# A change to a kernel

A Trainium2 kernel in raw Bass. Each change is traced through the code before it is run; then its result is given, and at the end why.

## The inputs

From the reference program:

~~~python
D_MODEL = 1024
BATCH = 1
SEQ = 256
DEPTH = 2
N_MIXERS = 4
D_FF = 2816
MEM_LEN = 256
X_HEADS = 4
X_HEAD_DIM = 128
X_WIDTH = X_HEADS * X_HEAD_DIM
POOL_WINDOWS = (2, 4, 8, 16)
POOL_GROUPS = len(POOL_WINDOWS)
POOL_GROUP_DIM = D_MODEL // POOL_GROUPS
DIFF_HEAD_DIM = 64
DIFF_HEADS = D_MODEL // (2 * DIFF_HEAD_DIM)
DIFF_QK = DIFF_HEADS * 2 * DIFF_HEAD_DIM
DIFF_V = DIFF_HEADS * 2 * DIFF_HEAD_DIM
Q_BLOCK = 128
MLSTM_HEADS = 4
MLSTM_HEAD_DIM = D_MODEL // MLSTM_HEADS
MLSTM_CONV = 4
MLSTM_CHUNK = 64
GLA_HEADS = 4
GLA_KEY_DIM = D_MODEL // 2 // GLA_HEADS
GLA_VALUE_DIM = D_MODEL // GLA_HEADS
GLA_GATE_RANK = 16
GLA_TAU = 16.0
GLA_CHUNK = 64
NORM_EPS = 1e-6
SUBLN_EPS = 1e-5
POOL_IN = D_MODEL + X_WIDTH
DIFF_IN = 2 * DIFF_QK + DIFF_V + X_WIDTH
MLSTM_IN = 4 * D_MODEL + 2 * MLSTM_HEADS + X_WIDTH
GLA_IN = 2 * GLA_HEADS * GLA_KEY_DIM + 2 * D_MODEL + GLA_GATE_RANK + X_WIDTH
MIX_OUT = D_MODEL + X_WIDTH
DEPTH_2 = 1
N_MEM = 256
NEG_INF = -1e30
def setup_inputs(seed=0):
    out = dict(first_inputs(seed))
    for name, value in second_inputs(seed + 1).items():
        if name != "x":
            out[name + "_2"] = value
    return out
def setup_inputs(seed=0):
    import zlib
    import numpy as np
    out = dict(_drawn_inputs(seed))
    spreads = {}
    factors = {'mem_norm_g': 5.274, 'diff_norm_g': 3.784}
    for name, (base, spread) in spreads.items():
        noise = np.random.default_rng([zlib.crc32(name.encode()), seed]).standard_normal(out[name].shape)
        drawn = base * np.exp(spread * noise) if base else spread * noise
        out[name] = __import__('jax').numpy.asarray(drawn.astype(out[name].dtype))
    for name, factor in factors.items():
        out[name] = (out[name] * factor).astype(out[name].dtype)
    return out
~~~

## The kernel

This version passes the check below. Parts that the changes do not touch are left out, as marked.

~~~python
import math
from contextlib import ExitStack
import numpy as np
import concourse.bass as bass
from concourse import mybir
F32 = mybir.dt.float32
F32R = mybir.dt.float32r
ALU = mybir.AluOpType
ACT = mybir.ActivationFunctionType
AX = mybir.AxisListType
P = 128
D = 1024
S = 256
KT = D // P
# ... lines 15 to 19 left out
RING = 3
# ... lines 21 to 31 left out
GAIN = {name: KT * n for n, name in enumerate(GAINS)}
DIFF_G = KT * len(GAINS)
N_VECS = DIFF_G + 1
TABLES = {}
# ... lines 36 to 42 left out
def tables():
    t = np.zeros((P, N_TABLES), np.float32)
    def put(name, a):
        at, width = TABLES[name]
# ... lines 47 to 83 left out
class Plan:
# ... lines 85 to 91 left out
        self.x_turned = 0
        self.mixed = 0
        self.tile_at = {}
        self.stat = 0
# ... lines 96 to 99 left out
        self.y_copied = 0
# ... lines 101 to 106 left out
        self.mem = 0
        self.hn = 0
    def add(self, kind, **k):
        k["kind"] = kind
        self.items.append(k)
        return k
# ... lines 113 to 126 left out
    def statistic(self, of, slot):
        self.add("stat", n=self.stat, of=of, slot=slot)
        self.stat += 1
# ... lines 130 to 138 left out
        it = self.add("prep", gain=gain, resid=resid, first=self.acts, acts_free=self.acts_users,
                      x_new=self.x_new, y=self.y, y_chunk=self.y_chunk, x_turned=self.x_turned, n=self.stat,
                      double=double, wait=wait)
# ... lines 142 to 210 left out
    def project(self, source, col, dest, at, of="x"):
# ... lines 212 to 215 left out
    def project_tokens(self, source, col, dest, at, of="x"):
        for k_half in range(2):
            self.chunk("rows_half", (*source, "half", (k_half, col)), e=self.e, k_half=k_half, dest=dest, at=at,
                       of=of, acts=self.acts if of == "x" else self.mem, free=self.bank_free(2))
# ... lines 220 to 306 left out
        self.pl, self.units, self.which = pl, units, which
        self.squared = self.normed = self.split = 0
# ... lines 309 to 324 left out
def make_plan():
    pl = Plan()
# ... lines 327 to 331 left out
        pl.draining = True
        for step in steps:
            assert step() != "blocked"
        pl.draining = False
# ... lines 336 to 363 left out
    pl.draining = True
    while next(ticks, "end") != "end":
        pass
    pl.draining = False
# ... lines 368 to 376 left out
        pl.tile_at[t] = pl.mixed
# ... lines 378 to 414 left out
    pl.ffn("ffn_w_up", "ffn_w_down", (1, 1), [
        lambda: pl.add("load_mem2_tok", c=pl.c),
        lambda: mem_stat(1),
        lambda: pl.spread("mem")])
    pl.prep("both", 0.5, pl.last_down, double=True)
    w = ("w_in_2", 0)
    moba = [unit_of(h, shape=CAUSAL, table="mask", scale=64 ** -0.5, q=("q", h // 2), k=("k", h // 2),
                    rows=(64 * (h % 2), 64 * (h % 2) + 64), v=("v", 64 * h), v_width=64, out="mix",
                    tile=h // 2, out_row=64 * (h % 2)) for h in range(8)]
    ret = [unit_of(h, shape=CAUSAL, table="decay", scale=1.0, q=("k", 4 + h // 2), k=("k", 6 + h // 2),
                   rows=(64 * (h % 2), 64 * (h % 2) + 64), v=("v", 512 + h * P), out="obuf") for h in range(4)]
    ticks = pl.ticks(moba[0:4] + ret + moba[4:8])
    norms = HeadNorms(pl, ret, "ret")
    pl.project(w, 0, "q", 0)
    pl.spread("x")
    pl.project(w, 512, "k", 0)
    pl.rope("q", 0, "moba", pl.read - 1)
    pl.project(w, 1536, "k", 4)
    pl.rope("k", 0, "moba", pl.read - 1)
    pl.ready(moba[0:4])
    pl.project(w, 1792, "k", 6)
    pl.rope("k", 4, "ret", pl.read - 1)
# ... lines 437 to 447 left out
    pl.add("gate_silu", read=pl.read - 1, at=0)
# ... lines 449 to 451 left out
    pl.add("gate_silu", read=pl.read - 1, at=2)
# ... lines 453 to 499 left out
def lay_out_chunk(inputs, source, out):
    name, idx, how, at = source
# ... lines 502 to 509 left out
        out.reshape(P, 4, 512)[...] = v.transpose(1, 0, 2)
    elif how == "cols":
        v = w.reshape(KT, P, -1)[:, :, at:at + COLS].transpose(1, 0, 2)
        out.reshape(P, KT, COLS)[...] = v
    elif how == "rows":
        v = w[2 * P * at:2 * P * (at + 1)].reshape(2, P, D).transpose(1, 0, 2)
        out.reshape(P, 2, D)[...] = v
    else:
        out.reshape(P, 8, COLS)[...] = w.reshape(8, P, COLS).transpose(1, 0, 2)
def build(nc, A, plan):
    items = plan.items
    N = plan.c
    assert len(plan.chunks) == N
    with ExitStack() as ctx:
        def sb(name, shape, dt=F32):
            return ctx.enter_context(nc.sbuf_tensor(name, shape, dt))
        def sem(name):
            return ctx.enter_context(nc.semaphore(name))
        raw = sb("raw", [P, RAW, CHUNK])
        w_hi = sb("w_hi", [P, RING, CHUNK], F32R)
        w_lo = sb("w_lo", [P, RING, CHUNK], F32R)
        x = sb("x_res", [P, 2, D])
        acts_h = sb("acts_h", [P, KT, S], F32R)
        acts_l = sb("acts_l", [P, KT, S], F32R)
        mix_h = sb("mix_h", [P, 12, S], F32R)
        mix_l = sb("mix_l", [P, 12, S], F32R)
        mem_k = sb("mem_k", [P, KT, S])
        mem_v = sb("mem_v", [P, 2, D])
        work = sb("work", [P, 3 * KT * S])
        obuf = sb("obuf", [P, KT, S])
        sq = sb("sq", [P, KT, S])
        four = sb("four", [P, 4, 512])
# ... lines 542 to 548 stand in the diff
        both_g = sb("both_g", [P, KT])
        tabs = sb("tabs", [P, N_TABLES])
        q_t = work[:, 0:KT * S].rearrange("p (k t) -> p k t", t=S)
        k_t = work[:, KT * S:2 * KT * S].rearrange("p (k t) -> p k t", t=S)
# ... lines 553 to 556 left out
        mem_tok = v_t
# ... lines 558 to 562 left out
        dests = {"q": q_t, "k": k_t, "xq": xq, "rg": xq, "mem_k": mem_k[:]}
        tok_dests = {"v": v_t, "mem_v": mem_v[:]}
        mem_sources = {"mem": k_t, "mem2": obuf[:]}
        mem_base = {"mem": MEM_TILE, "mem2": 4}
# ... lines 567 to 569 left out
        rotated = sq[:, 4:6, :]
        unread = [sq[:, 2 * b:2 * b + 2, :].rearrange("p a b -> p (a b)") for b in range(4)]
        p_slots = [four[:, 0, :], four[:, 1, :], sq[:, 6:8, :].rearrange("p a b -> p (a b)")]
        pt_slots = [four[:, 2, :], four[:, 3, :]]
        gate_s = four[:, 0, :].rearrange("p (t f) -> p t f", t=2)
        mid_tok = [four[:, 1 + n, :].rearrange("p (t f) -> p t f", t=2) for n in range(2)]
# ... lines 576 to 581 stand in the diff
        lam_prod = masked[:, 1, 0:128].rearrange("p (a b) -> p a b", a=2)
        def table(name):
            at, width = TABLES[name]
            return tabs[:, at:at + width]
        def gain_col(name, kt):
            if name == "both":
                return both_g[:, kt:kt + 1]
            at = GAIN[name] + kt
            return vecs[:, at:at + 1]
        eps_col = {0: table("eps")[:, 0:1], 1: table("eps")[:, 1:2]}
        ident, ones = table("ident"), table("ones")
        acc_bank = [ctx.enter_context(nc.psum_tensor(f"acc{b}", [P, 512], F32)) for b in range(4)]
        prod_bank = [ctx.enter_context(nc.psum_tensor(f"prod{b}", [P, 512], F32)) for b in range(2)]
        aux = ctx.enter_context(nc.psum_tensor("aux", [P, 512], F32))
        o_bank = ctx.enter_context(nc.psum_tensor("o_bank", [P, 2, S], F32))
        acc = [b[:] for b in acc_bank]
        prod_flat = [b[:] for b in prod_bank]
        prod = [b[:].rearrange("p (a b) -> p a b", a=2) for b in prod_bank]
        score = acc[0:2]
        p_turned = acc[2:4]
# ... lines 602 to 606 left out
        lam_loaded = sem("lam_loaded")
        mem_loaded = sem("mem_loaded")
        mem_tok_loaded = sem("mem_tok_loaded")
        gain_row_loaded = sem("gain_row_loaded")
        hi_done = sem("hi_done")
        lo_done = sem("lo_done")
        chunk_used = sem("chunk_used")
# ... lines 614 to 622 left out
        x_turned = sem("x_turned")
        acts_hi = sem("acts_hi")
        acts_lo = sem("acts_lo")
        mem_hi = sem("mem_hi")
        mem_lo = sem("mem_lo")
        y_squared = sem("y_squared")
# ... lines 629 to 636 stand in the diff
        score_done = sem("score_done")
        decayed = sem("decayed")
        max_done = sem("max_done")
# ... lines 640 to 657 left out
        by_name = {"acts_lo": acts_lo, "y_copied": y_copied, "exp_done": exp_done, "decayed": decayed,
# ... lines 659 to 678 left out
        def _(sp):
            weights = A["weights"]
            sp.dma_start(vecs[:], A["vecs"]).then_inc(vecs_loaded, 16)
            sp.dma_start(q_t[:, 0:4], A["x_t"][:, 0:4]).then_inc(xt_loaded[0], 16)
            sp.dma_start(raw[:, 0], weights[0]).then_inc(raw_loaded[0], 16)
            sp.dma_start(q_t[:, 4:8], A["x_t"][:, 4:8]).then_inc(xt_loaded[1], 16)
            sp.dma_start(raw[:, 1], weights[1]).then_inc(raw_loaded[1], 16)
            sp.dma_start(x[:], A["x"]).then_inc(x_loaded, 16)
            sp.dma_start(tabs[:], A["tabs"]).then_inc(tabs_loaded, 16)
# ... lines 688 to 698 left out
            for b in range(4):
                t, cols = piece(b)
                sp.wait_ge(x_new, first + b + 1)
                sp.dma_start(A["out"][:, t, cols], x[:, t, cols]).then_inc(stored, 16)
# ... lines 703 to 716 stand in the diff
                    pool.wait_ge(mixed, it["mixed"])
                    pool.dma_start(obuf[:], A["mem2_t"]).then_inc(mem_loaded, 16)
                elif kind == "second_squares":
                    pool.wait_ge(xf_done, 4)
                    pool.dma_start(grow[:], A["gain_rows"][1]).then_inc(gain_row_loaded, 16)
                elif kind == "post_sums" and it["row"] < 3:
                    pool.wait_ge(y_copied, it["y_copied"] + 4)
                    pool.dma_start(grow[:], A["gain_rows"][it["row"] + 1]).then_inc(gain_row_loaded, 16)
        @block.tensor
        def _(pe):
            seen = {"x": 0, "mem": 0, "mem2": 0}
            pending = []
            def column_passes(out, slot, a, moving_hi, moving_lo, first, last):
                wh, wl = w_hi[:, slot, a:a + P], w_lo[:, slot, a:a + P]
# ... lines 731 to 733 left out
            def token_passes(out, slot, a, still_hi, still_lo, first, last):
                wh, wl = w_hi[:, slot, a:a + 512], w_lo[:, slot, a:a + 512]
# ... lines 736 to 763 left out
            def columns_chunk(it):
                ready, hi, lo, base = operand(it["of"])
                slot, bank = it["c"] % RING, prod[it["e"] % 2]
# ... lines 767 to 776 left out
                mm.then_inc(chunk_used, 1)
            def tokens_chunk(it):
                of = it["of"]
                ready, hi, lo, base = operand(of)
                slot, k_half = it["c"] % RING, it["k_half"]
# ... lines 782 to 797 left out
                mm.then_inc(chunk_used, 1)
            def down_chunk(it):
                slot = it["c"] % RING
                for b in range(4):
# ... lines 802 to 807 left out
                    if b == 3:
                        mm.then_inc(chunk_used, 1)
# ... lines 810 to 819 left out
            def group_chunk(it):
                pe.wait_ge(acts_lo, it["acts"])
                for g in range(4):
# ... lines 823 to 831 left out
                    mm.then_inc(group_done if g < 3 else chunk_used, 1)
# ... lines 833 to 901 left out
            for it in items:
# ... lines 903 to 936 left out
                elif kind == "spread":
                    pe.wait_ge(rstd_done, it["stat"])
# ... lines 939 to 945 left out
                elif kind == "rope":
                    pe.wait_ge(prod_read, it["read"])
                    reader(pe, it["aux_reader"])
                    pe.matmul(aux[:], table("perm_" + it["which"]),
                              dests[it["dest"]][:, it["at"]:it["at"] + 2, :].rearrange("p a b -> p (a b)"),
# ... lines 951 to 957 left out
        def _(act):
            state = {"split": 0, "target": RING}
            def split(c):
                act.wait_ge(raw_loaded[c % RAW], 16 * (c // RAW + 1))
                if c >= RING:
                    act.wait_ge(chunk_used, c - RING + 1)
                act.copy(w_hi[:, c % RING], raw[:, c % RAW]).then_inc(hi_done, 1)
            def flush(upto=None):
                upto = state["target"] if upto is None else upto
                while state["split"] < min(upto, N):
                    split(state["split"])
                    state["split"] += 1
            def square(source, b):
                t, cols = piece(b)
                return act.activation(unread[b], source, ACT.Square, accum_out=ss[:, t, b // 2:b // 2 + 1])
            def acts_pair(it, bank):
                act.wait_ge(x_turned, it["x_turned"] + bank + 1)
                for i in range(2):
                    kt = 2 * bank + i
                    act.activation(acts_h[:, kt], acc[bank][:, i * S:(i + 1) * S], ACT.Copy,
                                   scale=gain_col(it["gain"], kt)).then_inc(acts_hi, 1)
            act.wait_ge(vecs_loaded, 16)
            for it in items:
                kind = it["kind"]
                if kind in ("up", "cols", "rows_half", "down", "group"):
                    flush()
                    if kind == "up" and it["k_half"]:
                        act.wait_ge(rstd_done, it["stat"])
                        for t in range(2):
                            if t:
                                act.wait_ge(chunk_used, it["c"] + 1)
# ... lines 989 to 993 left out
                            act.activation(gate_s[:, t], prod_flat[(it["e"] + t) % 2][:, 0:S], ACT.Silu,
                                           scale=rstd["x"][:, t:t + 1]).then_inc(silu_done, 1)
                    elif kind == "group":
                        for g in range(4):
                            if g < 3:
                                act.wait_ge(group_done, g + 1)
                            else:
                                act.wait_ge(chunk_used, it["c"] + 1)
                            for half in range(2):
                                act.activation(mix_h[:, 2 * g + half], prod[(it["e"] + g) % 2][:, half], ACT.Copy,
                                               scale=gain_col("pool_scale", 2 * g + half)).then_inc(mix_hi, 1)
                    state["target"] = it["c"] + 1 + RING
# ... lines 1006 to 1010 left out
                elif kind == "first_prep":
                    for kt in range(KT):
                        act.wait_ge(xt_loaded[kt // 4], 16)
                        act.activation(acts_h[:, kt], q_t[:, kt], ACT.Copy, scale=gain_col(it["gain"], kt)
                                       ).then_inc(acts_hi, 1)
                        if kt == 3:
                            flush(1)
                    flush(2)
                    act.wait_ge(x_loaded, 16)
                    for b in range(4):
                        t, cols = piece(b)
                        ins = square(x[:, t, cols], b)
                    ins.then_inc(squared, 1)
                    act.wait_ge(tabs_loaded, 16)
                elif kind == "prep":
                    flush(state["target"] - 1)
                    act.wait_ge(chunk_used, it["acts_free"])
                    act.wait_ge(acts_lo, it["first"])
                    for b in (0, 1):
                        act.wait_ge(x_new, it["x_new"] + b + 1)
                        t, cols = piece(b)
                        square(x[:, t, cols], b)
                    acts_pair(it, 0)
                    acts_pair(it, 1)
                    for b in (2, 3):
                        act.wait_ge(x_new, it["x_new"] + b + 1)
                        t, cols = piece(b)
                        ins = square(x[:, t, cols], b)
                    ins.then_inc(squared, 1)
                    acts_pair(it, 2)
                    acts_pair(it, 3)
                elif kind == "second_squares":
                    for b in range(4):
                        act.wait_ge(xf_done, b + 1)
                        t, cols = piece(b)
                        ins = square(x[:, t, cols], b)
                    ins.then_inc(squared, 1)
                elif kind == "post_sums":
                    flush(state["target"] - 1)
                    for b in range(4):
                        if b < 3:
                            act.wait_ge(acc_done, it["y"] + b - 2)
                        else:
                            act.wait_ge(chunk_used, it["y_chunk"])
                        square(acc[b], b).then_inc(y_squared, 1)
                elif kind == "mem_squares":
                    act.wait_ge(mem_tok_loaded, 16 * (it["which"] + 1))
                    for b in range(4):
                        t, cols = piece(b)
                        ins = square(mem_tok[:, t, cols], b)
                    ins.then_inc(squared, 1)
                elif kind == "mem_prep":
                    act.wait_ge(mem_loaded, 16 if it["source"] == "mem" else 32)
                    if it["users"]:
                        act.wait_ge(chunk_used, it["users"])
# ... lines 1066 to 1074 stand in the diff
                elif kind == "tick":
                    if it["T"] and it["T"][0]["table"] != "decay":
                        unit, j = it["T"]
# ... lines 1078 to 1084 left out
                    if it["S"] and it["S"][0]["table"] != "decay":
# ... lines 1086 to 1089 left out
                        for t, (at, width) in enumerate(unit["shape"]):
                            ins = act.activation(p_slots[j % 3][:, at:at + width], src[:, at:at + width], ACT.Exp,
                                                 bias=small[:, j % 3, 2 + t:3 + t], scale=unit["scale"],
                                                 accum_out=small[:, j % 3, 4 + t:5 + t])
                        ins.then_inc(exp_done, 1)
# ... lines 1095 to 1104 left out
                elif kind == "pool_split":
                    act.wait_ge(chunk_used, it["acts_free"])
# ... lines 1107 to 1110 left out
                elif kind == "head_squares":
# ... lines 1112 to 1114 left out
                    act.activation(hn_sq, obuf[:, 2 * pair:2 * pair + 2], ACT.Square).then_inc(hn_squared, 1)
                elif kind == "head_norm":
                    act.wait_ge(aux_done, it["aux"] + 1)
                    act.activation(hn_root.rearrange("p a b -> p (a b)"), aux[:], ACT.Sqrt,
                                   bias=eps_col[1 if it["which"] == "diff" else 0],
                                   scale=1.0 / P).then_inc(hn_rooted, 1)
# ... lines 1121 to 1125 left out
                elif kind == "gate_silu":
                    act.wait_ge(prod_read, it["read"])
                    act.activation(xq[:, it["at"]:it["at"] + 2], xq[:, it["at"]:it["at"] + 2],
                                   ACT.Silu).then_inc(gated, 1)
                elif kind == "lambda":
                    act.wait_ge(lam_part, 1)
# ... lines 1132 to 1138 stand in the diff
                                  ALU.subtract).then_inc(lo_done, 1)
            def flush(upto=None):
                upto = state["target"] if upto is None else upto
                while state["split"] < min(upto, N):
                    split(state["split"])
                    state["split"] += 1
            def own(ins):
# ... lines 1146 to 1156 stand in the diff
                    kt = 2 * bank + i
                    dve.scalar_tensor_tensor(out=acts_l[:, kt], in0=acc[bank][:, i * S:(i + 1) * S],
                                             scalar=gain_col(it["gain"], kt), in1=acts_h[:, kt].bitcast(F32),
                                             op0=ALU.mult, op1=ALU.subtract).then_inc(acts_lo, 1)
            def add_piece(it, b):
                t, cols = piece(b)
                if it["resid"] == "post":
                    dve.scalar_tensor_tensor(out=x[:, t, cols], in0=ybuf[:, t, cols], scalar=rstd["y"][:, t:t + 1],
                                             in1=x[:, t, cols], op0=ALU.mult, op1=ALU.add).then_inc(x_new, 1)
# ... lines 1166 to 1168 left out
                else:
                    dve.wait_ge(chunk_used, it["y_chunk"])
                dve.scalar_tensor_tensor(out=x[:, t, cols], in0=acc[b], scalar=it["resid"], in1=x[:, t, cols],
                                         op0=ALU.mult, op1=ALU.add).then_inc(x_new, 1)
            def weights(it):
# ... lines 1174 to 1176 left out
                if unit["table"] == "decay":
# ... lines 1178 to 1181 left out
                    dve.tensor_tensor(p[:, S:S + P], score[j % 2][:, S:S + P], d[:, 0:P],
                                      ALU.mult).then_inc(decayed, 1)
                else:
                    dve.wait_ge(exp_done, unit["max_n"][comp])
                    own(dve.reciprocal(small[:, j % 3, 6:8], small[:, j % 3, 4:6]))
                    if comp == 0:
                        for t, (at, width) in enumerate(unit["shape"]):
                            ins = dve.tensor_scalar(p[:, at:at + width], p[:, at:at + width],
                                                    small[:, j % 3, 6 + t:7 + t], None, ALU.mult)
                        if last:
                            ins.then_inc(weights_done, 1)
                        else:
                            own(ins)
                    else:
                        own(dve.tensor_scalar(small[:, j % 3, 6:8], small[:, j % 3, 6:8], lam[:, 8:9], None,
                                              ALU.mult))
                        for t, (at, width) in enumerate(unit["shape"]):
                            ins = dve.scalar_tensor_tensor(
# ... lines 1200 to 1202 left out
                        ins.then_inc(weights_done, 1)
            def tick(it):
                if it["S"] and it["S"][0]["table"] != "decay":
# ... lines 1206 to 1213 left out
                    for t, (at, width) in enumerate(unit["shape"]):
                        ins = dve.tensor_reduce(small[:, j % 3, t:t + 1], src[:, at:at + width], AX.X, ALU.max,
                                                negate=True)
                    own(ins)
                    dve.tensor_scalar(small[:, j % 3, 2:4], small[:, j % 3, 0:2], unit["scale"], None,
                                      ALU.mult).then_inc(max_done, 1)
                if it["V"] and it["V"][0]["out"] == "mix":
# ... lines 1221 to 1223 left out
                    for n in range(unit["out_tiles"]):
                        ins = dve.tensor_tensor(mix_l[r0:r1, unit["tile"] + n], o_bank[r0:r1, n],
                                                mix_h[r0:r1, unit["tile"] + n].bitcast(F32), ALU.subtract)
                        ins.then_inc(mixed, 1)
            dve.wait_ge(vecs_loaded, 16)
            own(dve.tensor_tensor(both_g[:], vecs[:, GAIN["final_norm_g"]:GAIN["final_norm_g"] + KT],
                                  vecs[:, GAIN["g_pre_mix"]:GAIN["g_pre_mix"] + KT], ALU.mult))
            for it in items:
                kind = it["kind"]
                if kind in ("up", "cols", "rows_half", "down", "group"):
                    flush()
# ... lines 1235 to 1240 stand in the diff
                                dve.wait_ge(aux_done, it["turned"])
                            dve.scalar_tensor_tensor(
                                out=mid_tok[m % 2][:, t], in0=prod_flat[(it["e"] + t) % 2][:, S:2 * S],
# ... lines 1244 to 1249 stand in the diff
                            else:
                                dve.wait_ge(half_done, it["half"])
                            dve.tensor_scalar(tok_dests[it["dest"]][:, t, it["at"]:it["at"] + 512],
                                              prod_flat[(it["e"] + t) % 2],
                                              rstd["x" if it["of"] == "x" else "mem"][:, t:t + 1], None,
                                              ALU.mult).then_inc(prod_read, 1)
                    elif kind == "cols":
                        dve.wait_ge(rb_done, it["rb"])
                        dve.wait_ge(chunk_used, c + 1)
                        if it["dest"] == "u":
                            out = padded[:, it["at"]:it["at"] + 2, PAD:PAD + S]
                        else:
                            out = dests[it["dest"]][:, it["at"]:it["at"] + 2]
                        dve.tensor_tensor(out, prod[it["e"] % 2],
                                          bcast(rb_of["x" if it["of"] == "x" else "mem"], 2),
                                          ALU.mult).then_inc(prod_read, 1)
                    elif kind == "group":
                        for g in range(4):
                            for half in range(2):
                                tile = 2 * g + half
                                dve.wait_ge(mix_hi, it["mix_hi"] + 2 * g + 2)
                                dve.scalar_tensor_tensor(
                                    out=mix_l[:, tile], in0=prod[(it["e"] + g) % 2][:, half],
                                    scalar=gain_col("pool_scale", tile), in1=mix_h[:, tile].bitcast(F32),
                                    op0=ALU.mult, op1=ALU.subtract).then_inc(mixed, 1)
                    state["target"] = c + 1 + RING
# ... lines 1276 to 1282 left out
                elif kind == "first_prep":
                    for kt in range(KT):
                        dve.wait_ge(acts_hi, kt + 1)
                        dve.scalar_tensor_tensor(out=acts_l[:, kt], in0=q_t[:, kt], scalar=gain_col(it["gain"], kt),
                                                 in1=acts_h[:, kt].bitcast(F32), op0=ALU.mult, op1=ALU.subtract
                                                 ).then_inc(acts_lo, 1)
                        if kt == 3:
                            flush(1)
# ... lines 1291 to 1296 stand in the diff
                        lo_pair(it, 1)
                    else:
                        for b in range(3):
                            add_piece(it, b)
                        lo_pair(it, 0)
# ... lines 1302 to 1308 stand in the diff
                    dve.wait_ge(gain_row_loaded, 16)
                    dve.wait_ge(x_turned, it["x_turned"])
                    for b in range(4):
                        t, cols = piece(b)
                        dve.tensor_tensor(x[:, t, cols], x[:, t, cols], grow[:, cols], ALU.mult).then_inc(xf_done, 1)
                elif kind == "post_sums":
                    dve.wait_ge(gain_row_loaded, 16 * (it["row"] + 1))
                    for b in range(4):
                        t, cols = piece(b)
                        dve.wait_ge(y_squared, it["y_copied"] + b + 1)
                        dve.tensor_tensor(ybuf[:, t, cols], acc[b], grow[:, cols], ALU.mult).then_inc(y_copied, 1)
                elif kind == "mem_prep":
                    for n, (kt, tile) in enumerate(zip(it["kts"], it["tiles"])):
                        dve.wait_ge(mem_hi, it["first"] + n + 1)
                        dve.scalar_tensor_tensor(out=mix_l[:, tile], in0=mem_sources[it["source"]][:, kt],
# ... lines 1324 to 1349 stand in the diff
                                                 scalar=rstd["y"][:, t:t + 1], in1=x[:, t, cols], op0=ALU.mult,
                                                 op1=ALU.add).then_inc(x_new, 1)
                elif kind == "lambda":
                    dve.wait_ge(lam_loaded, 16)
                    own(dve.tensor_tensor(lam_prod, lamb[:, :, 0], lamb[:, :, 1], ALU.mult))
                    dve.tensor_reduce(lam[:, 0:2], lam_prod, AX.X, ALU.add).then_inc(lam_part, 1)
                    dve.wait_ge(lam_part, 2)
                    own(dve.tensor_tensor(lam[:, 4:5], lam[:, 3:4], lam[:, 2:3], ALU.subtract))
                    own(dve.tensor_scalar(lam[:, 8:9], lam[:, 4:5], -LAM_INIT, None, ALU.add))
                    own(dve.tensor_scalar(lam[:, 9:10], vecs[:, DIFF_G:DIFF_G + 1], 1.0 - LAM_INIT, None,
                                          ALU.mult))
# ... lines 1361 to 1364 left out
                elif kind == "rope":
                    dve.wait_ge(aux_done, it["aux"] + 1)
                    t = dests[it["dest"]][:, it["at"]:it["at"] + 2]
                    rot = rotated
                    own(dve.tensor_tensor(rot, aux[:].rearrange("p (a b) -> p a b", a=2),
                                          bcast(table("sin_" + it["which"]), 2), ALU.mult))
                    own(dve.tensor_tensor(t, t, bcast(table("cos_" + it["which"]), 2), ALU.mult))
                    dve.tensor_tensor(t, t, rot, ALU.add).then_inc(roped, 1)
# ... lines 1373 to 1403 left out
                elif kind == "head_norm":
# ... lines 1405 to 1409 left out
                    if it["which"] == "diff":
                        dve.scalar_tensor_tensor(out=hn_on, in0=src, scalar=lam[:, 9:10], in1=r, op0=ALU.mult,
                                                 op1=ALU.mult).then_inc(hn_scaled, 1)
# ... lines 1413 to 1420 left out
                        tile = HN_TILE[it["which"]] + 2 * pair + n
# ... lines 1422 to 1424 left out
def number(plan):
    plan.score_reader, plan.o_reader, plan.squares = {}, {}, {}
    aux_reader = None
    late_readers = []
    n = dict(acc_turned=0, decay=0, o_copied=0, rope=0, max=0, turned=0, o_hi=0, mix_hi=0, mixed=0, hn=0, half=0,
             row=0, squared=0)
    last_stat = {}
    mid_aux = {}
    spreads = [it for it in plan.items if it["kind"] == "spread"]
    for it in plan.items:
        kind = it["kind"]
        if kind == "tick":
            if it["S"]:
# ... lines 1438 to 1442 left out
                else:
                    n["decay"] += 1
                    unit["d"] = n["decay"]
                    plan.score_reader[j] = ("decayed", n["decay"])
                if j in plan.late_steps:
                    late_readers = late_readers[-1:] + [plan.score_reader[j]]
# ... lines 1449 to 1455 left out
            if it["V"]:
                unit = it["V"][0]
                if unit["out"] == "mix":
# ... lines 1459 to 1461 left out
                    plan.o_reader[unit["u"]] = ("mixed", n["mixed"])
                else:
                    n["o_copied"] += 1
                    plan.o_reader[unit["u"]] = ("o_copied", n["o_copied"])
        elif kind == "stat":
# ... lines 1467 to 1472 stand in the diff
        elif kind == "turn_mid":
            mid_aux[it["m"]] = it["aux"] + 1
# ... lines 1475 to 1482 left out
        elif kind == "post_sums":
            n["row"] += 1
            it["row"] = n["row"]
# ... lines 1486 to 1500 left out
        elif kind == "cols":
            slot = "x" if it["of"] == "x" else "mem"
            it["rb"] = next(s["n"] + 1 for s in spreads if s["slot"] == slot and s["stat"] >= last_stat[slot])
        elif kind == "down":
            it["t"] = n["acc_turned"]
        if kind in ("up", "rows_half"):
# ... lines 1507 to 1514 stand in the diff
        if kind in ("cols", "rows_half", "group", "up"):
            it["late_readers"], late_readers = late_readers, []
    assert n["mixed"] == plan.mixed
def kernel(**inputs):
# ... lines 1519 to 1521 left out
    plan = make_plan()
    number(plan)
    weights = np.empty((plan.c, P, CHUNK), np.float32)
    for n, source in enumerate(plan.chunks):
        lay_out_chunk(inputs, source, weights[n])
    g = inputs["norm_g"]
    gains = {f"norm_g{i}{j}": g[i, j] for i in range(2) for j in range(3)}
    gains.update(mem_norm_g=inputs["mem_norm_g"], pool_scale=inputs["pool_scale"][0],
                 final_norm_g=inputs["final_norm_g"])
# ... lines 1531 to 1535 left out
    rows = np.ascontiguousarray(np.broadcast_to(rows[:, None, :], (4, P, D)))
# ... lines 1537 to 1542 left out
    A = {k: nc.dram_tensor(f"in_{k}_dram", a.shape, F32, kind="ExternalInput").ap() for k, a in arrays.items()}
    A["out"] = nc.dram_tensor("out_dram", (P, 2, D), F32, kind="ExternalOutput").ap()
# ... lines 1545 to 1548 left out
~~~

## The check

Each version is built for the chip and then run in the instruction-level simulator with its race detector on. The run must end, and the outputs must be finite and agree with the reference within bounds. A version can fail by a data race, a semaphore race, a deadlock, NaN or inf, wrong values, a read of memory that it has not written, or a refusal by the build. The simulator fills memory that was never written with NaN and refuses most reads of bytes that still belong to an earlier tile.

## Change 1, to the kernel above

~~~diff
--- before.py
+++ after.py
@@ -542,7 +542,7 @@
         masked = sb("masked", [P, 2, 384])
         grow = sb("grow", [P, D])
         rb = sb("rb", [P, 2, S])
-        stats = sb("stats", [P, 16])
+        stats = sb("stats", [P, 18])
         small = sb("small", [P, 3, 8])
         lam = sb("lam", [P, 12])
         vecs = sb("vecs", [P, N_VECS])
@@ -576,6 +576,7 @@
         ss = stats[:, 0:4].rearrange("p (t h) -> p t h", t=2)
         ms = stats[:, 4:6]
         root = stats[:, 6:8]
+        minus_half = stats[:, 16:18]
         rstd = {"x": stats[:, 8:10], "mem": stats[:, 10:12], "one": stats[:, 12:14], "y": stats[:, 14:16]}
         rb_of = {"x": rb[:, 0], "mem": rb[:, 1]}
         lamb = masked[:, 0, 0:256].rearrange("p (a b c) -> p a b c", a=2, b=2)
@@ -629,8 +630,7 @@
         y_copied = sem("y_copied")
         xf_done = sem("xf_done")
         squared = sem("squared")
-        ms_done = sem("ms_done")
-        rooted = sem("rooted")
+        pool_step = sem("pool_step")
         rstd_done = sem("rstd_done")
         rb_done = sem("rb_done")
         aux_done = sem("aux_done")
@@ -703,14 +703,39 @@
             sp.wait_ge(stored, 64)
         @block.gpsimd
         def _(pool):
-            pool.wait_ge(chunk_used, 1)
-            pool.dma_start(lamb, A["lambda"]).then_inc(lam_loaded, 16)
-            pool.dma_start(k_t, A["mem_t"]).then_inc(mem_loaded, 16)
-            pool.dma_start(mem_tok, A["mem"]).then_inc(mem_tok_loaded, 16)
-            pool.dma_start(grow[:], A["gain_rows"][0]).then_inc(gain_row_loaded, 16)
+            state = {"own": 0}
+            def own(ins):
+                ins.then_inc(pool_step, 1)
+                state["own"] += 1
+                pool.wait_ge(pool_step, state["own"])
+            def statistic(it):
+                n, r = it["n"], rstd[it["slot"]]
+                if it["of"] == "y":
+                    pool.wait_ge(y_squared, it["y_squared"])
+                else:
+                    pool.wait_ge(squared, plan.squares[n])
+                own(pool.tensor_tensor(ms, ss[:, :, 0], ss[:, :, 1], ALU.add))
+                if it["of"] == "xf":
+                    own(pool.tensor_tensor(ms, ms, rstd["one"], ALU.mult))
+                    own(pool.tensor_tensor(ms, ms, rstd["one"], ALU.mult))
+                own(pool.tensor_scalar(root, ms, 1.0 / D, 1e-6, ALU.mult, ALU.add))
+                if it["of"] == "xf":
+                    own(pool.tensor_tensor(root, root, minus_half, ALU.pow))
+                    pool.tensor_tensor(r, root, rstd["one"], ALU.mult).then_inc(rstd_done, 1)
+                else:
+                    pool.tensor_tensor(r, root, minus_half, ALU.pow).then_inc(rstd_done, 1)
+            own(pool.memset(minus_half, -0.5))
             for it in items:
                 kind = it["kind"]
-                if kind == "load_mem2_tok":
+                if kind == "stat":
+                    statistic(it)
+                    if it["n"] == 0:
+                        pool.wait_ge(chunk_used, 1)
+                        pool.dma_start(lamb, A["lambda"]).then_inc(lam_loaded, 16)
+                        pool.dma_start(k_t, A["mem_t"]).then_inc(mem_loaded, 16)
+                        pool.dma_start(mem_tok, A["mem"]).then_inc(mem_tok_loaded, 16)
+                        pool.dma_start(grow[:], A["gain_rows"][0]).then_inc(gain_row_loaded, 16)
+                elif kind == "load_mem2_tok":
                     pool.wait_ge(chunk_used, it["c"])
                     pool.dma_start(mem_tok, A["mem2"]).then_inc(mem_tok_loaded, 16)
                 elif kind == "load_mem2":
@@ -1066,9 +1091,6 @@
                     for kt, tile in zip(it["kts"], it["tiles"]):
                         act.activation(mix_h[:, tile], mem_sources[it["source"]][:, kt], ACT.Copy,
                                        scale=gain_col(it["gain"], kt)).then_inc(mem_hi, 1)
-                elif kind == "stat":
-                    act.wait_ge(ms_done, it["n"] + 1)
-                    act.activation(root, ms, ACT.Sqrt, bias=eps_col[0], scale=1.0 / D).then_inc(rooted, 1)
                 elif kind == "spread":
                     act.wait_ge(aux_done, it["aux"] + 1)
                     act.copy(rb_of[it["slot"]], aux[:, 0:S]).then_inc(rb_done, 1)
@@ -1132,7 +1154,7 @@
                     act.activation(lam[:, 2:4], lam[:, 0:2], ACT.Exp).then_inc(lam_part, 1)
         @block.vector
         def _(dve):
-            state = {"split": 0, "target": RING, "own": 0, "ms": 0}
+            state = {"split": 0, "target": RING, "own": 0}
             def split(c):
                 dve.wait_ge(hi_done, c + 1)
                 dve.tensor_tensor(w_lo[:, c % RING], raw[:, c % RAW], w_hi[:, c % RING].bitcast(F32),
@@ -1146,11 +1168,6 @@
                 ins.then_inc(dve_step, 1)
                 state["own"] += 1
                 dve.wait_ge(dve_step, state["own"])
-            def mean_square(n):
-                if plan.squares[n]:
-                    dve.wait_ge(squared, plan.squares[n])
-                dve.tensor_tensor(ms, ss[:, :, 0], ss[:, :, 1], ALU.add).then_inc(ms_done, 1)
-                state["ms"] = n + 1
             def lo_pair(it, bank):
                 dve.wait_ge(acts_hi, it["first"] + 2 * bank + 2)
                 for i in range(2):
@@ -1235,6 +1252,7 @@
                     c = it["c"]
                     if kind == "up" and it["k_half"]:
                         m = it["m"]
+                        dve.wait_ge(rstd_done, it["stat"])
                         for t in range(2):
                             dve.wait_ge(silu_done, 2 * m + t + 1)
                             if m >= 2 and t == 0:
@@ -1244,6 +1262,7 @@
                                 scalar=rstd["x"][:, t:t + 1], in1=gate_s[:, t], op0=ALU.mult, op1=ALU.mult
                             ).then_inc(mid_done, 1)
                     elif kind == "rows_half" and it["k_half"]:
+                        dve.wait_ge(rstd_done, it["stat"])
                         for t in range(2):
                             if t:
                                 dve.wait_ge(chunk_used, c + 1)
@@ -1291,6 +1310,7 @@
                     flush(2)
                 elif kind == "prep":
                     if it["resid"] == "post":
+                        dve.wait_ge(rstd_done, it["n"])
                         for b in range(4):
                             add_piece(it, b)
                         lo_pair(it, 0)
@@ -1302,7 +1322,6 @@
                         lo_pair(it, 1)
                         add_piece(it, 3)
                     flush(state["target"] - 1)
-                    mean_square(it["n"])
                     lo_pair(it, 2)
                     lo_pair(it, 3)
                 elif kind == "second_squares":
@@ -1324,26 +1343,13 @@
                                                  scalar=gain_col(it["gain"], kt), in1=mix_h[:, tile].bitcast(F32),
                                                  op0=ALU.mult, op1=ALU.subtract).then_inc(mem_lo, 1)
                 elif kind == "stat":
-                    r = rstd[it["slot"]]
                     if it["of"] == "xf":
-                        dve.wait_ge(squared, plan.squares[it["n"]])
-                        own(dve.tensor_tensor(ms, ss[:, :, 0], ss[:, :, 1], ALU.add))
-                        own(dve.tensor_tensor(ms, ms, rstd["one"], ALU.mult))
-                        dve.tensor_tensor(ms, ms, rstd["one"], ALU.mult).then_inc(ms_done, 1)
-                        dve.wait_ge(rooted, it["n"] + 1)
-                        own(dve.reciprocal(r, root))
-                        dve.tensor_tensor(r, r, rstd["one"], ALU.mult).then_inc(rstd_done, 1)
-                        dve.wait_ge(rstd_done, it["n"] + 1)
+                        dve.wait_ge(rstd_done, it["n"])
                         for t in range(2):
                             ins = dve.tensor_scalar(x[:, t], x[:, t], rstd["one"][:, t:t + 1], None, ALU.mult)
                         own(ins)
-                    else:
-                        if state["ms"] <= it["n"]:
-                            mean_square(it["n"])
-                        dve.wait_ge(rooted, it["n"] + 1)
-                        dve.reciprocal(r, root).then_inc(rstd_done, 1)
-                        dve.wait_ge(rstd_done, it["n"] + 1)
                 elif kind == "store":
+                    dve.wait_ge(rstd_done, plan.stat)
                     for b in range(4):
                         t, cols = piece(b)
                         dve.scalar_tensor_tensor(out=x[:, t, cols], in0=ybuf[:, t, cols],
@@ -1467,6 +1473,8 @@
             last_stat[it["slot"]] = it["n"] + 1
             if it["of"] != "y":
                 n["squared"] += 1
+            else:
+                it["y_squared"] = 4 * n["row"]
             plan.squares[it["n"]] = n["squared"] if it["of"] != "y" else None
         elif kind == "spread":
             it["aux_reader"], aux_reader = aux_reader, ("rb_done", it["n"] + 1)
@@ -1507,8 +1515,8 @@
             if it["k_half"]:
                 n["half"] += 1
                 it["half"] = n["half"]
+            it["stat"] = last_stat["x" if it["of"] == "x" else "mem"]
             if kind == "up":
-                it["stat"] = last_stat["x"]
                 if it["k_half"] and it["m"] >= 2:
                     it["turned"] = mid_aux[it["m"] - 2]
         it["late_readers"] = []
~~~

### Trace

1. The hunks, in order.
- `stats` grows from 16 to 18 columns, and `minus_half` is `stats[:, 16:18]`.
- Semaphores `ms_done` and `rooted` go; `pool_step` comes.
- The GpSimd block gains `own`, `statistic`, a memset and a `stat` branch. The first four DMAs move behind statistic 0.
- ScalarE loses its `stat` branch, with the wait on `ms_done` and the Sqrt.
- VectorE loses `state["ms"]` and `mean_square`, and `prep` loses its call.
- VectorE gains `rstd_done` waits in `up`, `rows_half`, `prep` of kind post, and `store`.
- VectorE's `stat` keeps only the xf scaling of `x`, behind `rstd_done >= it["n"]`.
- `number` adds `y_squared = 4 * row` and gives `stat` to `rows_half` too.

2. Space and names. The growth is 8 bytes per partition. Columns 16:18 do not overlap `rstd["y"]` at 14:16. `own(pool.memset(minus_half, -0.5))` writes them and waits for `pool_step` 1 before any `pow`. Each middle step of `statistic` is wrapped in `own`, so each Pool read of `ms` or `root` follows a completed write. The operands are all SBUF, so the rule that GpSimd cannot reach PSUM is kept. The Trainium skill does not say whether `pow` is available on that engine as a tensor_tensor; nothing printed refuses it.

3. Arithmetic. The old result was 1/sqrt(ms/D + 1e-6), and the new one is (ms/D + 1e-6) to the power -0.5. For xf, `ms` is multiplied twice by `rstd["one"]` and the result once, as before. The values agree.

4. Is the first statistic free of a cycle? `first_prep` on ScalarE squares `x` and brings `squared` to 1. It needs `x_loaded` from SP, not from Pool. Pool then waits for `chunk_used` 1, which depends on chunk 0 and the first activations. The later `mem_squares` waits for `mem_tok_loaded` 16, whose DMA Pool issues after starting statistic 0. That DMA does not formally wait for statistic 0's last `pow`, but its first add, the reader of `ss`, has passed `own`. No cycle, and `ss` is free there.

5. The y statistics. On the first trip `post_sums` sets row 1, and ScalarE raises `y_squared` once per piece, to 4. Pool waits for 4 * 1 = 4. The second row gives 8 and the third 12. `prep` of kind post waits for `rstd_done >= it["n"]`, where `it["n"]` counts the statistics already added, so the y statistic is finished. `store` waits for `plan.stat`, the total. These reads of `rstd["y"]` are covered.

6. Who now keeps ScalarE's next squares out of `ss` while Pool adds? The removed `act.wait_ge(ms_done, it["n"] + 1)` did so before. After a y statistic, ScalarE's `prep` squares wait for `x_new`, which VectorE raises only after `rstd_done`. After an x statistic before an FFN, the `up` branch on ScalarE waits for `rstd_done >= it["stat"]`. Those two paths close. The `prep(..., double=True)` path has neither, so it is followed next.

7. Numbers for the double prep. Call the statistic into slot "one" k and the xf statistic k+1. `prep` carries `n=self.stat`. Its ScalarE part squares four pieces into `ss` and raises `squared`. `second_squares` on ScalarE then waits only for `xf_done` b+1 and squares `x` into the same `ss`. VectorE raises `xf_done` after `gain_row_loaded` 16 and `x_turned`. The load of row 0 was issued long before, and `x_turned` is PE's. Neither depends on Pool's add for statistic k. The helper that appends these items is left out, so their exact spacing is not visible; within these branches, no wait orders the add before the overwrite.

8. The xf scaling itself. `second_squares` on ScalarE reads `x[:, t, cols]` for b = 0..3 and raises `squared` on the last. The old VectorE `stat` began with `dve.wait_ge(squared, plan.squares[it["n"]])`, so the in-place write came after all four reads. Now it begins with `dve.wait_ge(rstd_done, it["n"])`. With n = k+1 this asks for k+1 completed statistics, 0..k, so "one" is ready. It does not ask for statistic k+1, which alone waits for the squares.

9. Trip by hand. VectorE multiplies pieces 0..3 by `grow` and raises `xf_done` to 4. ScalarE may be starting piece 3 at that moment. If statistic k is already done, VectorE passes its wait and runs `dve.tensor_scalar(x[:, t], x[:, t], rstd["one"][:, t:t + 1], ...)` for t = 0 and then 1. ScalarE is still reading `x[:, 1, ...]`, and even its reads of t = 0 have no signal back to VectorE. These are two engines on the same SBUF bytes, one writing. The Trainium skill's architecture page says that engines run independently and are ordered only through semaphores.

10. Could something else order it? Pool's `second_squares` waits for `xf_done` 4, which VectorE itself raised. A VectorE `flush` between the two items could wait for a ScalarE `hi_done` issued after the squares, but neither item's branch calls `flush`; an intervening chunk would have to stand in the omitted lines. `rstd_done` at k+1 comes from Pool's statistic k, which waits only for the earlier `squared` count. Nothing printed closes it.

11. The remaining places. `rows_half` waits for the last statistic of its slot, and `cols` reads `rb` behind `rb_done`. `up` waits for `rstd_done` before reading `rstd["x"]`. Pool's grow reload waits for `y_copied` or `xf_done` as before, and its waits point to earlier work, so no cycle appears.

12. Weighing. The write of `x` by VectorE at the xf statistic lost its order against ScalarE's squares, and `ss` likewise lost its order between statistic k and `second_squares`. A race detector should report one of these before the final values are compared. Wrong values could follow from the same overlap but come later. The forecast is a data race; the residual doubt lies in the item spacing of the omitted prep helper and in `pow` on GpSimd.

Verdict before the run: it fails with a data race (chance of passing: 6 in 100).

### Result

The version failed with a data race.

~~~text
RaceCondition: Single-core race (core 0)
READ(x_res) without proper synchronization with prior op WRITE(x_res) which is DVE instruction #663, but this READ is only synchronized with DVE instructions through #658.
Prior Instruction I-11685 : DVE TensorTensor wait:S[x_turned]>=24 out=[dt.float32@x_res_set:[[2048, 128], [1, 512]]] in=[dt.float32@x_res_set:[[2048, 128], [1, 512]], dt.float32@grow_set:[[1024, 128], [1, 512]]] op=AluOpType.mult  update:S[xf_done]++1
Current Instruction I-11690 : DVE TensorScalarPtr wait:S[rstd_done]>=9 out=[dt.float32@x_res_set:[[2048, 128], [1, 1024]]] in=[dt.float32@x_res_set:[[2048, 128], [1, 1024]], dt.float32@stats_set+12:[[18, 128], [1, 1]]] op0=AluOpType.mult reverse0=False op1=AluOpType.bypass reverse1=False apply_transpose=False is_tensor_scalar_addr=False is_scalar_tensor_tensor=False is_tensor_tensor_scan=False negate_second_output=False 
~~~

## Trying a fix

Step 8 names the lost wait, but the message reports another pair: DVE #663, `x` times `grow` raising `xf_done`, against DVE I-11690, which reads `x` after `rstd_done>=9` and is ordered only through #658. The deleted `squared` wait ordered both, since ScalarE raises `squared` after `xf_done` 4. The change put `rstd_done >= it["n"]` in its place; the fix gives VectorE both waits. Removing ScalarE's `ms_done` wait also left step 7's overwrite of `ss`, and Pool's xf statistic reads `rstd["one"]` with no wait on its own last `pow`. One ScalarE wait for `rstd_done` at the prep's `n` plus 1, before the second squares, orders both: `squared` then carries it to Pool.

~~~diff
--- before.py
+++ after.py
@@ -1052,4 +1052,5 @@
                     act.wait_ge(chunk_used, it["acts_free"])
                     act.wait_ge(acts_lo, it["first"])
+                    state["stat"] = it["n"] + 1
                     for b in (0, 1):
                         act.wait_ge(x_new, it["x_new"] + b + 1)
@@ -1066,4 +1067,5 @@
                     acts_pair(it, 3)
                 elif kind == "second_squares":
+                    act.wait_ge(rstd_done, state["stat"])
                     for b in range(4):
                         act.wait_ge(xf_done, b + 1)
@@ -1345,4 +1347,5 @@
                 elif kind == "stat":
                     if it["of"] == "xf":
+                        dve.wait_ge(squared, plan.squares[it["n"]])
                         dve.wait_ge(rstd_done, it["n"])
                         for t in range(2):
~~~

The `squared` wait orders VectorE's scaling after its own four products and ScalarE's reads. The ScalarE wait protects `ss` and `rstd["one"]`. Neither should close a cycle: statistic k needs the earlier `squared`, and `xf_done` needs nothing from the second squares. No space is added. Remaining risks are an unprinted item between the prep and the second squares, another order that VectorE's old statistic waits gave, and the values from `pow`. A pass is likelier than not. Chance of passing: 80 in 100.

The patched version failed with a data race.

~~~text
RaceCondition: Single-core race (core 0)
READ(work) without proper synchronization with prior op WRITE(work) which is DVE instruction #961, but this READ is only synchronized with DVE instructions through #960.
Prior Instruction I-12285 : DVE TensorTensor wait:S[y_squared]>=9 out=[dt.float32@work_set+4096:[[6144, 128], [1, 512]]] in=[dt.float32@acc0_set:[[512, 128], [1, 512]], dt.float32@grow_set:[[1024, 128], [1, 512]]] op=AluOpType.mult  update:S[y_copied]++1
[cut]
~~~

### A second try, on top of the first

The first fault is gone and another that it hid now shows. DVE #961, waiting for `y_squared>=9`, is piece 0 of the third `post_sums`, writing `ybuf` in `work`; a later read is ordered only through #960. The reader is cut, likely VectorE's `store`. It waits for the last `rstd_done`, but Pool's y statistic waits only for ScalarE's `y_squared` 12. Rows 1 and 2 are ordered because Pool waits for `y_copied` before reloading `grow`; `row < 3` skips row 3. The change moved the adds and the old `ms_done` off VectorE, where they followed the copies. The y statistic must wait for `y_copied` too: both semaphores gain 4 per row, and that place serves both `ybuf` readers.

~~~diff
--- before.py
+++ after.py
@@ -713,4 +713,5 @@
                 if it["of"] == "y":
                     pool.wait_ge(y_squared, it["y_squared"])
+                    pool.wait_ge(y_copied, it["y_squared"])
                 else:
                     pool.wait_ge(squared, plan.squares[n])
~~~

At row 3 Pool waits for `y_copied` 12, so `rstd_done` carries all four `ybuf` copies to `store`; rows 1 and 2 already had that order. The copies need only `y_squared` and a `grow` load issued at row 2, so no cycle appears. Nearly the whole program precedes this message. What remains is a reader in a left-out line that relied on the old statistic waits, and the values that `pow` gives. Chance of passing: 88 in 100.

The patched version passed the check.

The pass bears out the `y_copied` wait and ends the reported races; nothing was run on a chip. It cures by ordering real accesses. At row 3 it gives up the overlap of Pool's statistic with VectorE's `ybuf` copies; rows 1 and 2 already had that order. The second try's "must" is too strong: a VectorE wait for `y_copied` 12 before the `store` reads would also order them. ScalarE's new wait before the second squares was never tested alone, so the `ss` fault rests on the printed lines. The first try was wrong to say that `rstd["one"]` needed it on Pool: the xf statistic's first add comes after that `pow`, and `own` waits for this add before `rstd["one"]` is read.

## Why change 1 failed

A wait orders what its signal follows. Before the change, the squares' signal followed VectorE's multiplies, and the y statistic's add followed the `ybuf` copies in VectorE's own order. After the change VectorE's scaling waited only for the statistic before the xf one, which does not follow the multiplies. At row 3 Pool's y statistic no longer followed the copies, so its completion did not prove them.

The rule comes from the messages. The Trainium skill's VectorE page also says that DRAIN does not make a same-engine read-after-write safe, but that one intervening VectorE operation removed the measured staleness. Three more piece multiplies follow the first named write if it is piece 0, as its `x_turned` wait suggests, so chip harm from that pair is unclear (not run). The same holds for the `ybuf` pair, where three more copies follow piece 0. The lost order against ScalarE's reads is a hazard between independent engines.

The trace in hindsight. The forecast was right, though by a neighbouring pair. Step 8 decided it: it found the removed `squared` wait and the count that stops one statistic short. It followed only ScalarE's reads and missed VectorE's own writes.

Step 12 is false in "A race detector should report one of these": the report was VectorE's write of `x` followed by VectorE's read.

Step 7's fault on `ss` is named by neither message; the patched version closes it with a ScalarE wait. Step 5 covered `rstd["y"]` but did not test `ybuf`, where the second race appeared. Steps 7 and 10 rested partly on left-out item order. The first result settles that no unseen wait ordered the scaling. The pass settles that the build accepts `pow` on GpSimd and that its values stay within the bounds in the simulator.

To carry over. When a statistic moves to another engine and a wait on its inputs is replaced by a count, list every access that the old wait or the old engine's own order covered, including the waiting engine's earlier writes to any buffer it then reads or updates in place.
